# A change to a kernel

A Trainium2 kernel in Tile. Each change is traced through the code before it is run; then its result is given, and at the end why.

## The inputs

From the reference program:

~~~python
D_MODEL = 1024
BATCH = 1
SEQ = 512
DEPTH = 1
PLE_DIM = 256
MIX_WIDTH = D_MODEL
ATTN_WIDTH = MIX_WIDTH // 2
SGU_WIDTH = MIX_WIDTH - ATTN_WIDTH
HEAD_DIM = 64
N_ATTN_HEADS = ATTN_WIDTH // HEAD_DIM
N_SGU_GROUPS = 4
SGU_GROUP_DIM = SGU_WIDTH // N_SGU_GROUPS
SGU_CHUNK = 128
DILATION_PAIRS = ((128, 1), (512, 4), (2048, 16))
QBLK = 128
D_FF = ((8 * D_MODEL + 3 * 256 - 1) // (3 * 256)) * 256
PROJ_COLS = 3 * ATTN_WIDTH + 2 * SGU_WIDTH
EPS = 1e-6
NEG = -1e30
DEPTH_2 = 2
N_MIXERS = 2
N_A_LAYERS = (DEPTH_2 + 1) // 2
N_B_LAYERS = DEPTH_2 // 2
Q_BLOCK = 128
SB_HEADS = 16
SB_HEAD_DIM = D_MODEL // SB_HEADS
DSA_HEADS = 16
DSA_LATENT = 128
DSA_V_DIM = D_MODEL // DSA_HEADS
IDX_HEADS = 8
IDX_DIM = 64
TOPK_MAX = 256
DSA_IN = DSA_HEADS * DSA_LATENT + DSA_LATENT + IDX_HEADS * IDX_DIM + IDX_DIM + IDX_HEADS
NUM_BUCKETS = 32
MAX_DISTANCE = 128
FFN_DIM = 2816
CONV_W = 3
RMS_EPS = 1e-6
NEG_2 = -1e30
_drawn_inputs = setup_inputs
def setup_inputs(seed=0):
    out = dict(first_inputs(seed))
    for name, value in second_inputs(seed + 1).items():
        if name != "x":
            out[name + "_2"] = value
    return out
def setup_inputs(seed=0):
    import zlib
    import numpy as np
    out = dict(_drawn_inputs(seed))
    spreads = {}
    factors = {'sgu_ln_g': 3.478,
     'sgu_ln_b': 6.822,
     'b_pe_gate': 8.0,
     'ada_b_2': 6.372,
     'norm_mix_2': 6.356,
     'norm_ffn_2': 4.896,
     'dsa_q_norm_2': 8.0,
     'dsa_k_norm_2': 8.0,
     'rel_bias_2': 5.067,
     'ffn_conv_b_2': 8.0}
    for name, (base, spread) in spreads.items():
        noise = np.random.default_rng([zlib.crc32(name.encode()), seed]).standard_normal(out[name].shape)
        drawn = base * np.exp(spread * noise) if base else spread * noise
        out[name] = __import__('jax').numpy.asarray(drawn.astype(out[name].dtype))
    for name, factor in factors.items():
        out[name] = (out[name] * factor).astype(out[name].dtype)
    return out
~~~

## The kernel

This version passes the check below. Parts that the changes do not touch are left out, as marked.

~~~python
import itertools
import math
from contextlib import ExitStack
import concourse.bass as bass
import concourse.tile as tile
from concourse import mybir
F32 = mybir.dt.float32
F32R = mybir.dt.float32r
BF16 = mybir.dt.bfloat16
AF = mybir.ActivationFunctionType
ALU = mybir.AluOpType
PSUM = bass.MemoryType.PSUM
P = 128
S = 512
NB = S // P
D = 1024
KD = D // P
DFF = 2816
KF = DFF // P
EPS = 1e-6
NEG = -1e30
SENT = -3.0e38
TOPK = 128
AH, SBH, DH, IH = 8, 16, 16, 8
UNIT = 1024
BANKS = {"mm": 3, "sc": 2, "po": 1}
COLS = {}
# ... lines 28 to 37 left out
NCOLS = _n
def t5_buckets():
    out = []
    for n in range(S):
        if n < 16:
            out.append(n)
        else:
            v = 16 + int(math.log(n / 16) / math.log(128 / 16) * 16)
            out.append(min(v, 31))
    return out
class K:
    def __init__(self, tc, a, stop=99):
        self.tc, self.nc, self.a, self.stop = tc, tc.nc, a, stop
        self.n = 0
        self.turn = 0
        self.last = None
    def t(self, pool, shape, dt=F32, tag="t", bufs=None):
        self.n += 1
        return pool.tile(list(shape), dt, name=f"{tag}_{self.n}", tag=tag, bufs=bufs)
    def order(self, on):
        self.last = [] if on else None
    def queue(self, ins):
        if self.last is not None:
            for before in self.last:
                self.tc.add_manual_dep(ins.ins, before.ins.name,
                                       mybir.DependencyInfo(mybir.DependencyClass.NoSync, mybir.DependencyReason.DATA),
                                       reason="issue order")
            self.last = [ins]
    def matmul(self, *args, **kw):
        self.queue(self.nc.tensor.matmul(*args, **kw))
    def transpose(self, *args):
        self.queue(self.nc.tensor.transpose(*args))
    def unit(self, src, widths=(512, 512), eng=None):
        nc = self.nc
        n, raw = sum(widths), src
        if src is not self.first:
            raw = self.t(self.wp, [P, UNIT], F32, "raw", bufs=4)
            nc.sync.dma_start(raw[:, :n], src[:, :n])
        out, c = [], 0
        for w in widths:
            hi = self.t(self.wp, [P, 512], F32R, "whi", bufs=7)
            lo = self.t(self.wp, [P, 512], F32R, "wlo", bufs=7)
            nc.scalar.copy(hi[:, :w], raw[:, c:c + w])
            (eng or nc.vector).tensor_sub(lo[:, :w], raw[:, c:c + w], hi[:, :w].bitcast(F32))
            out.append((hi, lo))
            c += w
        return out
    def mm3(self, out, wh, wl, xh, xl, start, stop):
        mm = self.matmul
        mm(out, wl, xh, start=start, stop=False)
        mm(out, wh, xh, start=False, stop=False)
        mm(out, wh, xl, start=False, stop=stop)
# ... lines 90 to 104 left out
    def slabs(self, pss, parts, xs, m=P, per=4, ks=None, n=None):
        for _ in self.slab_steps(pss, parts, xs, m, per, ks, n):
            pass
    def slab_steps(self, pss, parts, xs, m=P, per=4, ks=None, n=None):
        n = n or len(xs)
        pause = False
        for k in range(n) if ks is None else ks:
            xh, xl = xs[k]
            s = slice(k % per * m, k % per * m + m)
            for ps, w in zip(pss, parts):
                if pause:
                    yield
                pause = True
                hi, lo = w[k // per]
                self.mm3(ps, hi[:, s], lo[:, s], xh, xl, k == 0, k == n - 1)
    def tokmajor(self, pss, srcs, xs):
        for _ in self.tok_steps(pss, srcs, xs):
            pass
    def tok_steps(self, pss, srcs, xs):
        w = []
        for k in range(KD):
            xh, xl = xs(k) if callable(xs) else xs[k]
            if k % 2 == 0:
                w = self.unit(srcs[k // 2])
            hi, lo = w[k % 2]
            for tb in range(NB):
                ts = slice(tb * P, (tb + 1) * P)
                self.mm3(pss[tb], xh[:, ts], xl[:, ts], hi, lo, k == 0, k == KD - 1)
                if (k, tb) != (KD - 1, NB - 1):
                    yield
    def bank(self, tag):
        return self.t(self.pp, [P, S], F32, tag, bufs=BANKS[tag])
    def any_ps(self):
        self.turn = (self.turn + 1) % 5
        return self.bank("sc" if self.turn > 2 else "mm")
    def mm_ps(self):
        return self.bank("mm")
    def sc_ps(self):
        return self.bank("sc")
    def tr_ps(self):
        return self.t(self.pp, [P, 2, S], F32, "tt", bufs=1)[:, 0, :]
    def four(self):
        return [self.bank("mm"), self.bank("mm"), self.bank("mm"), self.bank("po")]
    def add_square(self, acc, src, pool=None, tag="acc", eng=None):
        if acc is None:
            return self.square(src, self.t(pool or self.sp, [P, S], F32, tag, bufs=1))
        (eng or self.nc.gpsimd).tensor_add(acc, acc, self.square(src))
        return acc
    def square(self, src, out=None):
        sq = self.t(self.sp, [P, S], F32, "sq", bufs=2) if out is None else out
        self.nc.scalar.activation(sq, src, AF.Square)
        return sq
    def rsqrt(self, x, tag="rc", bufs=3, scale=1.0, pool=None):
# ... lines 158 to 160 left out
        nc.vector.tensor_single_scalar(i, x.bitcast(mybir.dt.int32), 1, op=ALU.logical_shift_right)
        nc.vector.tensor_scalar(i, i, -1.0, float(0x5F3759DF), op0=ALU.mult, op1=ALU.add)
        y = i.bitcast(F32)
        t = self.t(self.sp, [P, 16], F32, "rst", bufs=2)[:, :n]
        for k in range(3):
            z = self.t(pool or self.sp, [P, n], F32, tag, bufs=bufs) if k == 2 else y
            nc.vector.tensor_mul(t, y, y)
            nc.vector.scalar_tensor_tensor(t, t, -0.5, x, op0=ALU.mult, op1=ALU.mult)
            nc.vector.scalar_tensor_tensor(z, t, 1.5, y, op0=ALU.add, op1=ALU.mult)
        if scale != 1.0:
            nc.vector.tensor_scalar(z, z, scale, None, op0=ALU.mult)
        return z
    def stats(self, src, ones, out=None):
        rc = self.norm_cols(src, ones)
        return rc, self.norm_rows(rc, out)
    def norm_cols(self, src, ones):
        nc = self.nc
        pc = self.tr_ps()
        for tb in range(NB):
            self.matmul(pc[:, tb:tb + 1], src[:, tb * P:(tb + 1) * P], ones[:, 0:1], start=True, stop=True)
        ms = self.t(self.sp, [P, NB], F32, "ms", bufs=2)
        nc.vector.tensor_scalar(ms, pc[:, :NB], EPS, None, op0=ALU.add)
        rc = self.t(self.sp, [P, NB], F32, "rc", bufs=3)
        nc.gpsimd.tensor_tensor(rc, ms, self.mhalf[:, :NB], op=ALU.pow)
        return rc
    def norm_rows(self, rc, out=None):
# ... lines 187 to 193 left out
        if out == "bc":
            R = self.t(self.cp, [P, D], F32, "bc", bufs=1)[:, :S]
        else:
            R = self.t(self.sp, [P, S], F32, "R", bufs=1) if out is None else out
        nc.vector.tensor_copy(R, pb)
        return R
    def split(self, src, i, kind="h", pool=None):
        pool = pool or self.xp
        hi = self.t(pool, [P, S], F32R, f"{kind}h{i}", bufs=1)
        lo = self.t(pool, [P, S], F32R, f"{kind}l{i}", bufs=1)
        self.nc.scalar.copy(hi, src)
        self.nc.vector.tensor_sub(lo, src, hi.bitcast(F32))
        return hi, lo
    def split_scaled(self, src, col, i, kind="h", pool=None):
        pool = pool or self.xp
        tags = (f"hl{2 * i}", f"hl{2 * i + 1}") if kind == "hl" else (f"{kind}h{i}", f"{kind}l{i}")
        hi, lo = (self.t(pool, [P, S], F32R, tag, bufs=1) for tag in tags)
        self.x3 = self.nc.scalar.activation(hi, src, AF.Copy, scale=col)
        self.nc.vector.scalar_tensor_tensor(lo, src, col, hi.bitcast(F32), op0=ALU.mult, op1=ALU.subtract)
        return hi, lo
    def col(self, name, i=0):
        c = COLS[name] + i
        return self.consts[:, c:c + 1]
    def build(self):
        tc, nc, a = self.tc, self.nc, self.a
        with ExitStack() as ctx:
            cp = ctx.enter_context(tc.tile_pool(name="const", bufs=1))
            self.wp = ctx.enter_context(tc.tile_pool(name="w", bufs=1))
            self.xp = ctx.enter_context(tc.tile_pool(name="x", bufs=1))
            self.sp = ctx.enter_context(tc.tile_pool(name="small", bufs=1))
            self.dp = ctx.enter_context(tc.tile_pool(name="dram", bufs=1, space=bass.MemoryType.DRAM))
            self.pp = ctx.enter_context(tc.tile_pool(name="banks", bufs=1, space=PSUM))
            self.cp = cp
            X = [self.t(self.xp, [P, S], F32, f"X{k}") for k in range(KD)]
# ... lines 228 to 235 left out
            self.ident = self.t(cp, [P, P], F32, "ident")
            nc.gpsimd.memset(self.ident, 0.0)
            nc.gpsimd.affine_select(self.ident, self.ident, pattern=[[-1, P]], compare_op=ALU.not_equal,
                                    fill=1.0, base=0, channel_multiplier=1)
            self.ones1k = self.t(cp, [P, 1], F32, "ones1k")
# ... lines 241 to 249 left out
            self.ada = iter(())
            self.mod = [self.t(cp, [P, 48], F32, f"mod{l}") for l in range(2)]
            self.A = [self.t(cp, [P, KD], F32, f"A{b}") for b in range(4)]
            self.bsh = [self.t(cp, [P, 4], F32, f"bsh{b}") for b in range(4)]
            X, M, R = self.mixer_a(X, raw)
            if self.stop == 1:
                for k in range(KD):
                    self.post(X, M, R, k)
                return self.dump(X)
# ... lines 259 to 272 left out
    def dump(self, X):
        for k in range(KD):
            self.nc.sync.dma_start(self.a["out"][:, k], X[k])
    def mixer_a(self, X, raw):
        tc, nc, a = self.tc, self.nc, self.a
        xs = []
        def take(k):
            if k > 1:
                nc.sync.dma_start(X[k], a["x"][:, k])
            xs.append(self.split_scaled(X[k], self.col("ln_pre_mix", k), k))
            return xs[k]
        with ExitStack() as ctx:
            mp = ctx.enter_context(tc.tile_pool(name="mixa", bufs=1))
            gctx = ctx.enter_context(ExitStack())
            pm2 = gctx.enter_context(tc.tile_pool(name="gate", bufs=1))
# ... lines 288 to 290 left out
            row = self.t(self.cp, [P, D], F32, "bc", bufs=1)[:1]
            nc.gpsimd.dma_start(row, a["c"])
            silu = nc.scalar.activation(row, row, AF.Silu)
            self.tc.add_manual_dep(silu.ins, self.x3.ins.name, mybir.DependencyInfo(mybir.DependencyClass.NoSync, mybir.DependencyReason.DATA), reason="issue order")
            self.c_row = self.dp.tile([1, D], F32, name="c_row", tag="c_row")
            nc.gpsimd.dma_start(self.c_row, row)
            acc = None
            for k in range(KD):
                acc = self.add_square(acc, X[k])
            rc0, R0 = self.stats(acc, self.ones1k)
            pv = self.four()
            self.tokmajor(pv, [w0[8 + i] for i in range(4)], xs)
            V = []
# ... lines 304 to 308 left out
            nc.scalar.dma_start(wmT, a["wsT"])
            nc.gpsimd.affine_select(wmT, wmT, pattern=[[0, 4], [1, P]], compare_op=ALU.is_ge, fill=0.0,
                                    base=0, channel_multiplier=-1)
            bsr = self.t(pm2, [1, 512], F32, "bsr")
# ... lines 313 to 326 left out
            lnr = self.t(pm2, [P, 16], F32, "lnr")
            nc.vector.tensor_scalar(lnr, mv[:, :, 1], EPS, None, op0=ALU.add)
            lnr2 = self.rsqrt(lnr, "lnr2", 1, pool=pm2)
            pr = self.sc_ps()
# ... lines 331 to 334 left out
            RB = self.t(pm2, [P, 4, P], F32, "RB")
            nc.scalar.copy(RB, pr.rearrange("p (g i) -> p g i", g=4))
            for tb in range(NB):
                for g in range(4):
                    gs, c = slice(g * P, (g + 1) * P), tb * 4 + g
                    nc.vector.tensor_scalar(zt[tb][:, gs], zt[tb][:, gs], mv[:, c, 0:1], lnr2[:, c:c + 1],
                                            op0=ALU.subtract, op1=ALU.mult)
            sacc, ms = None, [None] * 8
            for g in range(4):
# ... lines 344 to 353 left out
                nc.vector.scalar_tensor_tensor(m.rearrange("p (b i) -> p b i", b=NB),
                                               pmx.rearrange("p (b i) -> p b i", b=NB), self.col("sgu_ln_g"),
                                               RB[:, g:g + 1, :].to_broadcast([P, NB, P]), op0=ALU.mult, op1=ALU.add)
                nc.vector.tensor_mul(u, u, m)
                ms[4 + g] = self.split_scaled(u, self.col("sgu_out_norm", g), 4 + g, "m", mp)
                sacc = self.add_square(sacc, u, mp, "sacc")
            dist, base = self.dilated_bias(pm2, mp)
            gctx.close()
            at = ctx.enter_context(tc.tile_pool(name="atta", bufs=1))
# ... lines 363 to 365 left out
            def project(i, j):
                ps = self.mm_ps()
                yield from self.slab_steps([ps], [self.unit(w0[12 + 2 * i + j])], xs)
                if j == 0:
                    self.stack_q(qs[i % 2], ps, -0.125, R0)
                else:
                    ks[i] = self.stack_k(at, ps, R0)
            bias = {}
            def block(h, qb):
                if qb == 0:
                    bias[h] = self.t(at, [P, S], F32, "Bt", bufs=1)
                    nc.vector.scalar_tensor_tensor(bias[h], dist, 2.0 ** (-8.0 * (h + 1.0) / AH), base, op0=ALU.mult, op1=ALU.add)
                L = (qb + 1) * P
                ps = self.sc_ps()
                self.stacked(ps, qs[h // 2 % 2], ks[h // 2], h % 2, qb)
                sb = self.t(at, [P, S], F32, "sb", bufs=2)
                nm = self.t(at, [P, 1], F32, "nm", bufs=3)
                nc.vector.tensor_tensor_reduce(sb[:, :L], ps[:, :L], bias[h][:, S - L:], scale=1.0,
                                               scalar=3.0e38, op0=ALU.add, op1=ALU.min, accum_out=nm)
                return self.softmax(at, sb, nm, L, -1.0)
            def av(i, A):
                o, tr, mul = self.av(at, A, lambda kb, h: V[kb][:, (2 * i + h) * 64:(2 * i + h + 1) * 64], nc.scalar.copy)
                def end():
                    if i < 2:
                        ms[i] = self.split_scaled(o, self.col("attn_out_norm", i), i, "m", mp)
                    else:
                        ms[i] = self.split_scaled(o, self.col("attn_out_norm", i), i, "hl")
                    aacc[0] = self.add_square(aacc[0], o)
                return tr, mul, end
            M, macc = [], None
# ... lines 396 to 426 left out
            for n in range(8):
# ... lines 428 to 434 left out
                nc.vector.tensor_add(M[n], M[n], m)
                macc = self.add_square(macc, M[n], eng=nc.vector if n == 7 else None)
                if n:
                    nc.scalar.mul(M[n - 1], M[n - 1], self.col("ln_post_mix", n - 1))
            nc.scalar.mul(M[7], M[7], self.col("ln_post_mix", 7))
        _, R = self.stats(macc, self.ones1k, out="bc")
        return X, M, R
    def attend(self, pairs, block, av, filler, budget, ahead=0):
        A = None
# ... lines 444 to 446 left out
        for i in range(-1, pairs):
# ... lines 448 to 463 left out
            A = nxt
# ... lines 465 to 467 left out
    def stack_q(self, out, src, scale, R=None):
        nc = self.nc
        if R is not None:
            f = self.t(self.sp, [P, S], F32, "sq", bufs=2)
            nc.vector.scalar_tensor_tensor(f, src, scale, R, op0=ALU.mult, op1=ALU.mult)
            src, scale = f, 1.0
        for h in range(2):
            hs, other = slice(h * 64, h * 64 + 64), slice(64 - h * 64, 128 - h * 64)
            nc.scalar.activation(out[hs, h, :], src[hs], AF.Copy, scale=scale)
            nc.vector.scalar_tensor_tensor(out[other, h, :], src[hs], scale, out[hs, h, :].bitcast(F32),
                                           op0=ALU.mult, op1=ALU.subtract)
    def stack_k(self, pool, src, R=None):
        nc = self.nc
# ... lines 481 to 485 left out
        for h in range(2):
            hs, other = slice(h * 64, h * 64 + 64), slice(64 - h * 64, 128 - h * 64)
            nc.scalar.copy(k[hs, h, 0, :], src[hs])
            nc.vector.tensor_sub(k[hs, h, 1, :], src[hs], k[hs, h, 0, :].bitcast(F32))
            nc.sync.dma_start(k[other, h].bitcast(F32), k[hs, h].bitcast(F32))
        return k
    def stacked(self, ps, q, k, h, qb, stop=True):
        n = max((qb + 1) * P, 256)
        for j in (1, 0):
            self.matmul(ps[:, :n], q[:, h, qb * P:(qb + 1) * P], k[:, h % k.shape[1], j, :n], start=j == 1, stop=stop and j == 0)
    def post(self, X, M, R, k):
        self.nc.vector.tensor_mul(M[k], M[k], R)
        self.nc.vector.tensor_add(X[k], X[k], M[k])
    def dilated_bias(self, pool, keep):
        nc = self.nc
        dist = self.t(keep, [P, S], F32, "dist")
        nc.gpsimd.iota(dist, pattern=[[-1, S]], base=S - P, channel_multiplier=1, allow_small_or_imprecise_dtypes=True)
        cnt = self.t(pool, [P, S], F32, "cnt")
        nc.vector.memset(cnt, 0.0)
        nc.vector.tensor_scalar(cnt, dist, 128.0, None, op0=ALU.is_le)
        for r in (4, 16):
            eq = self.t(pool, [P, S], F32, "eq", bufs=1)
            di = self.t(pool, [P, S], mybir.dt.int32, "di", bufs=1)
            nc.gpsimd.iota(di, pattern=[[-1, S]], base=S, channel_multiplier=1)
            nc.vector.tensor_single_scalar(di, di, r - 1, op=ALU.bitwise_and)
            nc.vector.tensor_copy(eq, di)
# ... lines 512 to 514 left out
        t2 = self.t(pool, [P, S], F32, "lt2")
        nc.vector.tensor_scalar(base, cnt, 0.0, 1e30, op0=ALU.is_equal, op1=ALU.mult)
        for c in (2, 3):
            nc.vector.tensor_scalar(t2, cnt, float(c), -math.log(c), op0=ALU.is_equal, op1=ALU.mult)
            nc.vector.tensor_add(base, base, t2)
        nc.gpsimd.affine_select(base, base, pattern=[[-1, S]], compare_op=ALU.is_ge, fill=1e30,
                                base=S - P, channel_multiplier=1)
        return dist, base
    def softmax(self, pool, sb, nm, L, sign):
        nc = self.nc
        e = self.t(pool, [P, L], F32, f"A{L}", bufs=4)
        den = self.t(pool, [P, 1], F32, "den", bufs=3)
        nc.scalar.activation(e, sb[:, :L], AF.Exp, bias=nm, scale=sign, accum_out=den)
        rd = self.t(pool, [P, 1], F32, "rd", bufs=2)
        nc.vector.reciprocal(rd, den)
        nc.vector.tensor_scalar(e, e, rd, None, op0=ALU.mult)
        return e
    def av(self, pool, A, V, copy):
        nc = self.nc
        out, at = self.bank("po"), {}
        def tr(kb):
            n = S - kb * P
            pt = self.t(self.pp, [P, 2, S], F32, "tt", bufs=1)
            for h in range(2):
                for qb in range(kb, NB):
                    self.transpose(pt[:, h, (qb - kb) * P:(qb - kb + 1) * P], A[h][qb][:, kb * P:(kb + 1) * P], self.ident)
            at[kb] = self.t(pool, [P, 2, S], F32, "AT", bufs=2)
            if copy is None:
                nc.vector.tensor_copy(at[kb][:, 0, :n], pt[:, 0, :n])
                nc.scalar.copy(at[kb][:, 1, :n], pt[:, 1, :n])
            else:
                copy(at[kb][:, :, :n], pt[:, :, :n])
        def mul(kb):
            for h in range(2):
                self.matmul(out[h * 64:h * 64 + 64, kb * P:], V(kb, h), at[kb][:, h, :S - kb * P], start=kb == 0, stop=kb == NB - 1)
        return out, tr, mul
    def ffn_a(self, X, M, R):
        tc, nc, a = self.tc, self.nc, self.a
        acc, xs = None, []
        with tc.tile_pool(name="ffn", bufs=1) as fp:
            ps = self.four()
            w = self.units([a["w_gate_up"][i] for i in range(4)])
            for k in range(KD):
                self.post(X, M, R, k)
                xs.append(self.split_scaled(X[k], self.col("ln_pre_ffn", k), k))
            self.slabs(ps, w, xs)
            for k in range(KD):
                acc = self.add_square(acc, X[k])
            _, R = self.stats(acc, self.ones1k)
            self.ada = (step for l in range(2) for step in self.ada_steps(l))
            hs = []
            for n in range(KF):
                if n > 1:
                    for j in range(2):
                        ps.append(self.any_ps())
                        self.slabs(ps[-1:], [self.unit(a["w_gate_up"][2 * n + j])], xs)
                        self.step()
                pg, pu = ps[:2]
                ps = ps[2:]
                g = self.t(fp, [P, S], F32, "g", bufs=2)
                nc.vector.tensor_mul(g, pg, R)
                nc.scalar.activation(g, g, AF.Silu)
                u = self.t(fp, [P, S], F32, "u", bufs=2)
                nc.vector.tensor_mul(u, pu, R)
                nc.gpsimd.tensor_mul(g, g, u)
                hs.append(self.split(g, n, "H", fp))
            es = []
            for k in range(2):
                e = self.t(self.sp, [P, S], F32, "sq", bufs=2)
                nc.scalar.dma_start(e, a["p"][:, k])
                hi = self.t(fp, [P, S], F32R, "g", bufs=2)
                lo = self.t(fp, [P, S], F32R, "u", bufs=2)
                nc.scalar.copy(hi, e)
                nc.vector.tensor_sub(lo, e, hi.bitcast(F32))
                es.append((hi, lo))
            M, macc = [], None
            for n in range(8):
                ps = self.down(a["w_down"][n], hs)
                macc = self.add_square(macc, ps, eng=nc.vector if n == 7 else None)
                M.append(self.t(self.xp, [P, S], F32, f"hh{n}", bufs=1))
                nc.scalar.mul(M[n], ps, self.col("ln_post_ffn", n))
                self.step(3 if n < 6 else n == 6)
            _, R = self.stats(macc, self.ones1k, out="psum")
            E = []
            for n in range(8):
                if n % 4 == 0:
                    w = self.unit(a["w_pe_proj"][n // 4], (512, 512))
                ps = self.bank("sc" if n % 2 else "mm")
                hi, lo = w[n % 4 // 2]
                c = n % 2 * 256
                self.slabs([ps], [[(hi[:, c:], lo[:, c:])]], es)
                e = self.t(fp, [P, S], F32, f"Hh{n}", bufs=1)
                nc.scalar.copy(e, ps)
                E.append(e)
            ps = self.four()
            w = self.units([a["w_pe_gate"][i] for i in range(4)])
            xs = []
            for k in range(KD):
                self.post(X, M, R, k)
                xs.append(self.split(X[k], 8 + k, "H", fp))
            if self.stop == 2:
                return "stop"
            self.begin()
            for n in range(8):
                if n == 0:
                    self.slabs(ps, w, xs)
                elif n > 3:
                    ps = [self.mm_ps()]
                    self.slabs(ps, [self.unit(a["w_pe_gate"][n])], xs)
                g = self.t(fp, [P, S], F32, "g", bufs=2)
                nc.scalar.activation(g, ps.pop(0), AF.Sigmoid, bias=self.col("b_pe_gate", n))
                nc.vector.tensor_mul(g, g, E[n])
                nc.vector.tensor_add(X[n], X[n], g)
                self.finish(X, n, 0)
                self.step(n < 6)
    def down(self, src, hs):
        ps = self.any_ps()
        w = self.unit(src[:, :1024]) + self.unit(src[:, 1024:2048]) + self.unit(src[:, 2048:], (512, 256))
        self.slabs([ps], [w], hs)
        return ps
    def broadcast_row(self, src):
        cb = self.t(self.cp, [P, D], F32, "bc", bufs=1)
        self.nc.sync.dma_start(cb, src)
        return cb
    def step(self, n=1):
        for _ in range(n):
            next(self.ada, None)
    def dots(self, jobs):
        nc, raw = self.nc, None
        for i, (src, row, out) in enumerate(jobs):
            raw = self.t(self.wp, [P, D], F32, "ada", bufs=1)
            nc.sync.dma_start(raw, src)
            yield
            self.tc.keep_in_program_order(
                nc.vector.tensor_tensor_reduce(raw, raw, row, scale=1.0, scalar=0.0, op0=ALU.mult, op1=ALU.add, accum_out=out))
    def ada_steps(self, l):
        nc, a = self.nc, self.a
        crow = bass.AP(tensor=self.c_row.tensor, offset=self.c_row.offset, ap=[[0, P], [1, D]])
        cb = self.broadcast_row(crow)
        mod = self.mod[l]
        c = COLS[f"ada_b{l}"]
        def columns(f0, f1):
            yield from self.dots([(a["ada_w"][l, f], cb, mod[:, f:f + 1]) for f in range(f0, f1)])
            nc.vector.tensor_add(mod[:, f0:f1], mod[:, f0:f1], self.consts[:, c + f0:c + f1])
        yield from columns(0, 40)
        for j, norm in enumerate(("norm_mix", "norm_ffn")):
            cn = COLS[f"{norm}{l}"]
            nc.vector.scalar_tensor_tensor(self.A[2 * l + j], mod[:, 24 * j + 8:24 * j + 16], 1.0, self.consts[:, cn:cn + KD],
                                           op0=ALU.add, op1=ALU.mult)
        for _ in range(3):
            yield
        pt = self.tr_ps()
        self.transpose(pt[:40, :P], mod[:, :40], self.ident)
        rows = self.t(self.sp, [P, S], F32, "sq", bufs=2)[:40, :P]
        nc.scalar.copy(rows, pt[:40, :P])
        flat = self.dp.tile([40, P], F32, name=f"mods{l}", tag=f"mods{l}")
        nc.sync.dma_start(flat, rows)
        for j in range(2):
            b = 2 * l + j
            sh = self.broadcast_row(bass.AP(tensor=flat.tensor, offset=flat.offset + 24 * j * P, ap=[[0, P], [1, D]]))
            yield from self.dots([(a["w_first"][b, i], sh, self.bsh[b][:, i:i + 1]) for i in range(4)])
        cb = self.broadcast_row(crow)
        yield from columns(40, 48)
    def begin(self):
        self.acc, self.xd = None, []
    def finish(self, X, n, b):
        self.xd.append(self.split_scaled(X[n], self.A[b][:, n:n + 1], n))
        self.acc = self.add_square(self.acc, X[n])
    def residual(self, X, n, ps, l, gate, b):
        self.nc.vector.scalar_tensor_tensor(X[n], ps, self.mod[l][:, gate * 8 + n:gate * 8 + n + 1], X[n],
                                            op0=ALU.mult, op1=ALU.add)
        if b < 4:
            self.finish(X, n, b)
        else:
            self.nc.sync.dma_start(self.a["out"][:, n], X[n])
    def enter(self, X, b, ws):
        nc = self.nc
        pss = [self.bank("mm"), self.bank("mm"), self.bank("sc"), self.bank("po")]
        w = self.units(ws)
        self.slabs(pss, w, self.xd, ks=range(0, 2))
        rc = self.norm_cols(self.acc, self.ones1k)
        self.slabs(pss, w, self.xd, ks=range(2, 3))
        R = self.norm_rows(rc)
        self.slabs(pss, w, self.xd, ks=range(3, KD))
        def slab(i, out=None, raw=False):
            u = self.t(self.sp, [P, S], F32, "sq", bufs=2) if out is None else out
            nc.vector.tensor_mul(u, pss[i], R)
            if raw:
                return u, self.bsh[b][:, i:i + 1]
            nc.scalar.activation(u, u, AF.Identity, bias=self.bsh[b][:, i:i + 1])
            return u
        mod, sh = self.mod[b // 2], 24 * (b % 2)
        def operand(pool, tag):
            xs = []
            for k in range(KD):
                hi = self.t(self.xp, [P, S], F32R, f"hh{k}", bufs=1)
                lo = self.t(self.xp, [P, S], F32R, f"hl{k}", bufs=1)
                f = self.t(pool, [P, S], F32, tag(k), bufs=1)
                (nc.gpsimd if k % 4 else nc.vector).tensor_mul(f, X[k], R)
                nc.vector.tensor_scalar(f, f, self.A[b][:, k:k + 1], mod[:, sh + k:sh + k + 1], op0=ALU.mult, op1=ALU.add)
                nc.scalar.copy(hi, f)
                nc.vector.tensor_sub(lo, f, hi.bitcast(F32))
                xs.append((hi, lo))
            return xs
        return slab, operand
    def project(self, X, src, ms, l, gate, b):
        state = {}
        def start(k):
            if not state:
                state.update(ps=[self.mm_ps() for _ in range(3)], w=self.units([src[i] for i in range(3)]), k=0)
            for j in range(state["k"], k):
                yield from self.slab_steps(state["ps"], state["w"], ms, ks=[j], n=KD)
                yield
            state["k"] = k
        def early():
            yield from start(KD - 2)
            state["ps"].append(self.sc_ps())
            state["w"].append(self.unit(src[3]))
            yield from self.slab_steps(state["ps"][3:], state["w"][3:], ms, ks=range(KD - 2), n=KD)
            yield
            yield from start(KD - 1)
        def rest():
            self.begin()
            ps, w = state["ps"], state["w"]
            self.slabs(ps, w, ms, ks=range(state["k"], KD))
            for n in range(KD):
                if not ps:
                    ps = [self.mm_ps()]
                    self.slabs(ps, [self.unit(src[n])], ms)
                self.residual(X, n, ps.pop(0), l, gate, b)
        return early, rest
    def mixer_sb(self, X):
        tc, nc, a = self.tc, self.nc, self.a
        with tc.tile_pool(name="sb", bufs=1) as mp:
            w = a["sb_w_in"]
            slab, operand = self.enter(X, 0, [w[8 + i] for i in range(4)])
            identb = self.t(mp, [P, P], BF16, "identb")
            nc.vector.tensor_copy(identb, self.ident)
            dmask = self.t(mp, [P, S], F32, "keep", bufs=2)[:, :P]
            nc.vector.memset(dmask, 0.0)
            nc.gpsimd.affine_select(dmask, dmask, pattern=[[-1, P]], compare_op=ALU.is_gt, fill=NEG, base=0, channel_multiplier=1)
            dmaskb = self.t(mp, [P, P], BF16, "dmaskb")
            nc.vector.tensor_copy(dmaskb, dmask)
            zero = self.t(mp, [P, 1], F32, "zero")
            nc.vector.memset(zero, 0.0)
            V = [self.t(mp, [P, 1024], F32, f"v{tb}") for tb in range(NB)]
            qs, ks = [self.t(mp, [P, 2, S], F32R, f"qs{b}") for b in range(2)], {}
            def take(i, j, src):
                if j == 0:
                    self.stack_q(qs[i % 2], src, 0.125)
                else:
                    ks[i] = self.stack_k(mp, src)
# ... lines 767 to 770 left out
            def values(half, pv):
                yield from self.tok_steps(pv, [w[4 * half + i] for i in range(4)], xs)
                for tb in range(NB):
                    nc.scalar.copy(V[tb][:, half * 512:(half + 1) * 512], pv[tb])
            ms = []
            def block(h, qb):
                L = (qb + 1) * P
# ... lines 778 to 784 left out
                nc.vector.tensor_tensor_scan(keep[:, :L][:, ::-1], keep[:, :L][:, ::-1], zero.to_broadcast([P, L]), 1.0,
                                             op0=ALU.mult, op1=ALU.add)
                nc.gpsimd.tensor_mul(beta[:, :L - 1], beta[:, :L - 1], keep[:, 1:L])
                return beta
            def av(i, A):
                o, tr, mul = self.av(mp, A, lambda kb, h: V[kb][:, (2 * i + h) * 64:(2 * i + h + 1) * 64], None if i == 7 else nc.vector.tensor_copy)
                def end():
                    if i < 6:
                        ms.append(self.split(o, i, "m", mp))
                        return
                    m = self.t(mp, [P, 2, 2, S], F32R, "k", bufs=2)
                    nc.scalar.copy(m[:, 0, 0, :], o)
                    nc.vector.tensor_sub(m[:, 0, 1, :], o, m[:, 0, 0, :].bitcast(F32))
                    ms.append((m[:, 0, 0, :], m[:, 0, 1, :]))
                return tr, mul, end
            def filler():
                tt = self.t(self.pp, [P, 2, S], F32, "tt", bufs=1)
                yield from values(1, [tt[:, 0, :], tt[:, 1, :], self.bank("po"), self.mm_ps()])
                yield
                for i in range(2, 8):
                    for j in (1, 0):
                        pq = self.mm_ps()
                        yield from self.slab_steps([pq], [self.unit(w[8 + 2 * i + j])], xs)
                        take(i, j, pq)
                        yield
                yield from early()
            for _ in values(0, [self.mm_ps(), self.mm_ps(), self.mm_ps(), self.sc_ps()]):
                pass
            early, rest = self.project(X, a["sb_w_out"], ms, 0, 2, 1)
            self.attend(SBH // 2, block, av, filler(), (38, 18, 15, 19, 14, 17, 11, 10, 12))
            rest()
    def ffn_conv(self, X, l):
        tc, nc, a = self.tc, self.nc, self.a
        with tc.tile_pool(name="ffn", bufs=1) as fp:
            w = a["ffn_w_up"][l]
            cc = self.t(fp, [P, 4, 44], F32, "conv")
            nc.sync.dma_start(cc, a["conv"][l])
            slab, operand = self.enter(X, 2 * l + 1, [w[i] for i in range(4)])
            xs = operand(fp, lambda k: f"Hh{14 + k}")
            hs = []
            for n in range(KF):
                ys = []
                for j in range(2):
                    if n < 2:
                        ps = slab(2 * n + j)
                    else:
                        ps = self.any_ps()
                        self.slabs([ps], [self.unit(w[2 * n + j])], xs)
                        self.step(n > 3)
                    f = j * KF + n
                    y = self.t(fp, [P, S], F32, "gu"[j], bufs=2)
                    tap = [cc[:, t, f:f + 1] for t in range(3)]
                    nc.scalar.activation(y, ps, AF.Identity, bias=cc[:, 3, f:f + 1], scale=tap[2])
                    for d in (1, 2):
                        nc.vector.scalar_tensor_tensor(y[:, d:], ps[:, :S - d], tap[2 - d], y[:, d:], op0=ALU.mult, op1=ALU.add)
                    ys.append(y)
                g, u = ys
                nc.scalar.activation(g, g, AF.Silu)
                nc.gpsimd.tensor_mul(g, g, u)
                hs.append(self.split(g, n, "H", fp))
            self.begin()
            for n in range(8):
                ps = self.down(a["ffn_w_down"][l, n], hs)
                self.step(2)
                self.residual(X, n, ps, l, 5, 2 * l + 2)
    def mixer_dsa(self, X):
        tc, nc, a = self.tc, self.nc, self.a
        with ExitStack() as ctx:
            Tw = self.Tw
            mp = ctx.enter_context(tc.tile_pool(name="dsa", bufs=1))
            w = a["dsa_w_in"]
            slab, operand = self.enter(X, 2, [w[i] for i in range(4)])
            xs = operand(mp, lambda k: f"q{8 + k}")
            lat = slab(0, self.t(mp, [P, S], F32, "q13"))
            def index_query(i, u, bias):
                q = self.t(mp, [P, 2, S], F32R, f"v{i}")
                for h in range(2):
                    hs, other = slice(h * 64, h * 64 + 64), slice(64 - h * 64, 128 - h * 64)
                    nc.scalar.activation(q[hs, h, :], u[hs], AF.Identity, bias=bias[hs])
                    nc.vector.scalar_tensor_tensor(q[other, h, :], u[hs], bias[hs], q[hs, h, :].bitcast(F32),
                                                   op0=ALU.add, op1=ALU.subtract)
                return q
            qi = [index_query(i, *slab(1 + i, raw=True)) for i in range(3)]
            pq = self.mm_ps()
            self.slabs([pq], [self.unit(w[4])], xs)
            q = self.t(mp, [P, 2, S], F32R, "v3")
            self.stack_q(q, pq, 1.0)
            qi.append(q)
            pk = self.mm_ps()
            self.slabs([pk[:72]], [self.unit(w[5], (288, 288))], xs, m=72)
            ki = self.t(mp, [P, 1, 2, S], F32R, "AT", bufs=2)
            for h in range(2):
                hs = slice(h * 64, h * 64 + 64)
                nc.scalar.copy(ki[hs, 0, 0, :], pk[0:64])
                if h == 0:
                    nc.vector.tensor_sub(ki[hs, 0, 1, :], pk[0:64], ki[hs, 0, 0, :].bitcast(F32))
                else:
                    nc.scalar.copy(ki[hs, 0, 1, :], ki[0:64, 0, 1, :].bitcast(F32))
            wiT = self.t(mp, [P, S], F32, "Th", bufs=2)[:IH]
            nc.scalar.mul(wiT, pk[64:72], IH ** -0.5)
            pw = self.tr_ps()
            for qb in range(NB):
                self.transpose(pw[:, qb * IH:(qb + 1) * IH], wiT[:, qb * P:(qb + 1) * P], self.ident[:IH, :IH])
            wi = self.t(mp, [P, NB, IH], F32, "wi")
            nc.vector.tensor_copy(wi, pw[:, :NB * IH].rearrange("p (b h) -> p b h", b=NB))
            work, left = [None] * NB, {}
            def index(qb, h):
                L = (qb + 1) * P
                if h == 0:
# ... lines 894 to 899 left out
                if h == 0:
                    nc.vector.tensor_scalar(isc[:, :L], r[:, :L], wi[:, qb, 0:1], None, op0=ALU.mult)
                else:
                    nc.vector.scalar_tensor_tensor(isc[:, :L], r[:, :L], wi[:, qb, h:h + 1], isc[:, :L],
                                                   op0=ALU.mult, op1=ALU.add)
                if h == IH - 1:
                    nc.gpsimd.affine_select(isc[:, L - P:L], isc[:, L - P:L], pattern=[[-1, P]], compare_op=ALU.is_ge,
                                            fill=NEG, base=0, channel_multiplier=1)
                    left[qb] = TOPK // 8
            def rounds(n):
                for _ in range(n):
                    if not left:
                        return
                    qb = max(left, key=lambda q: left[q] * (q + 3))
                    left[qb] -= 1
                    if not left[qb]:
                        del left[qb]
                    L = (qb + 1) * P
                    m8 = self.t(mp, [P, 8], F32, "m8", bufs=8)
                    nc.vector.max(m8, work[qb][:, :L])
                    nc.vector.match_replace(work[qb][:, :L], m8, work[qb][:, :L], SENT)
# ... lines 921 to 923 left out
            def query(h):
                pq = self.mm_ps()
                yield from self.slab_steps([pq], [self.unit(w[6 + h], eng=nc.gpsimd)], xs)
                q = self.t(mp, [P, S], F32, f"q{h}")
                nc.scalar.copy(q, pq)
                Q.append(q)
            def norms(h, n=4):
                rows = self.t(self.sp, [P, S], F32, "R", bufs=1)
                for j in range(n):
# ... lines 933 to 935 left out
                    self.matmul(pn[js], ones32, sq, start=True, stop=True)
                    nc.scalar.copy(rows[js], pn[js])
                yield
                yield
# ... lines 940 to 942 left out
                ms_ = self.t(mp, [P, NB, n], F32, f"qms{n}", bufs=2)
                nc.vector.tensor_scalar(ms_, pt.rearrange("p (b j r) -> p b j r", b=NB, j=4)[:, :, :n, 0], EPS, None, op0=ALU.add)
                r_ = self.rsqrt(ms_.rearrange("p b j -> p (b j)"), f"rq{h}", 1, 128.0 ** -0.5, mp)
                neg = self.t(mp, [P, NB * n], F32, f"rn{h}")
                nc.vector.tensor_scalar(neg, r_, -1.0, None, op0=ALU.mult)
                inv = self.t(mp, [P, NB * n], F32, f"ri{h}")
                nc.vector.reciprocal(inv, r_)
                for j in range(n):
                    rq.append([x.rearrange("p (b j) -> p b j", b=NB)[:, :, j] for x in (r_, neg, inv)])
            V = []
            def ahead():
# ... lines 954 to 969 left out
                kn.append(self.t(mp, [P, S], F32, "kn"))
                nc.vector.scalar_tensor_tensor(kn[0], lat, gg, Rk, op0=ALU.mult, op1=ALU.mult)
                for tb in range(NB):
                    V.append(self.t(mp, [P, 1024], F32, f"v{tb}"))
                for half in range(2):
                    for tb in range(NB):
                        ts = slice(tb * P, (tb + 1) * P)
                        ps = self.mm_ps()
                        self.mm3(ps, lh[:, ts], ll[:, ts], wu[half][0], wu[half][1], True, True)
                        nc.scalar.copy(V[tb][:, half * 512:(half + 1) * 512], ps)
                        yield
                        next(norm, None)
# ... lines 982 to 989 left out
            ll = self.t(mp, [P, S], F32R, "q15")
            nc.scalar.copy(lh, lat)
            nc.vector.tensor_sub(ll, lat, lh.bitcast(F32))
            kn, steps = [], ahead()
# ... lines 994 to 1010 left out
            for qb in range(NB):
                L = (qb + 1) * P
# ... lines 1013 to 1015 left out
                else:
                    pk_ = work[qb]
                    nc.vector.tensor_scalar(pk_[:, :L], work[qb][:, :L], SENT, NEG, op0=ALU.not_equal, op1=ALU.mult)
                nc.gpsimd.affine_select(pk_[:, L - P:L], pk_[:, L - P:L], pattern=[[-1, P]], compare_op=ALU.is_ge,
                                        fill=NEG, base=0, channel_multiplier=1)
                pick[qb] = pk_
            ms = []
            def biases():
                for h in range(DH):
                    th = self.t(mp, [P, S], F32, "Th", bufs=2)
                    nc.sync.dma_start(th, bass.AP(tensor=Tw.tensor, offset=Tw.offset + h * 1024, ap=[[1, P], [1, S]]))
                    for qb in range(NB):
                        L = (qb + 1) * P
                        bm = self.t(mp, [P, S], F32, "sb", bufs=4)
                        nc.scalar.activation(bm[:, :L], th[:, :L][:, ::-1], AF.Copy, scale=rq[h][2][:, qb:qb + 1])
                        nc.gpsimd.tensor_add(bm[:, :L], bm[:, :L], pick[qb][:, :L])
                        yield bm
            bias = biases()
            bms = [next(bias) for _ in range(2)]
            def block(h, qb):
                L = (qb + 1) * P
                ps = self.sc_ps()
                self.matmul(ps[:, :L], Q[h][:, qb * P:(qb + 1) * P], kn[:, :L], start=True, stop=True)
                r, neg, inv = (x[:, qb:qb + 1] for x in rq[h])
                bm = bms.pop(0)
                nm = self.t(mp, [P, 1], F32, "nm", bufs=4)
                nc.vector.tensor_tensor_reduce(bm[:, :L], ps[:, :L], bm[:, :L], scale=1.0, scalar=SENT,
                                               op0=ALU.add, op1=ALU.max, accum_out=nm)
                nc.vector.tensor_scalar(nm, nm, neg, None, op0=ALU.mult)
                bms.extend(itertools.islice(bias, 1))
                return self.softmax(mp, bm, nm, L, r)
            def av(i, A):
                o, tr, mul = self.av(mp, A, lambda kb, h: V[kb][:, (2 * i + h) * 64:(2 * i + h + 1) * 64], nc.scalar.copy)
                def end():
                    hi = self.t(mp, [P, S], F32R, f"q{2 * i}")
                    lo = self.t(mp, [P, S], F32R, f"q{2 * i + 1}")
                    nc.scalar.copy(hi, o)
                    nc.vector.tensor_sub(lo, o, hi.bitcast(F32))
                    ms.append((hi, lo))
                return tr, mul, end
            def filler():
                norm = iter(())
                for h in range(10, 16):
                    for _ in query(h):
                        yield
                        next(norm, None)
                    yield
                    if h in (11, 13, 15):
                        norm = norms(h, 4 if h == 11 else 2)
                for _ in early():
                    yield
                    next(norm, None)
# ... lines 1068 to 1070 left out
    def rel_bias(self, pool):
        nc, a = self.nc, self.a
        rb = self.t(self.cp, [DH, 32], F32, "rb")
        nc.gpsimd.dma_start(rb, a["rel_bias"])
        row = self.t(pool, [P, 2, S], F32, "AT", bufs=2).rearrange("p a b -> p (a b)")[:DH]
        b = t5_buckets()
# ... lines 1077 to 1083 left out
        for v, x0, x1 in runs:
            nc.gpsimd.tensor_copy(row[:, x0:x1], rb[:, v:v + 1].to_broadcast([DH, x1 - x0]))
        self.Tw = self.dp.tile([DH, 1024], F32, name="Tw", tag="Tw")
        nc.gpsimd.dma_start(self.Tw, row)
def lay_out(i):
    import numpy as np
    def c(x):
        return np.ascontiguousarray(x)
    def fm(w):
        k, n = w.shape
        return c(w.reshape(k // P, P, n // P, P).transpose(2, 1, 0, 3).reshape(n // P, P, k))
    def tm(w):
        m = w.shape[1] // 512
        return c(w.reshape(4, 2, P, m, 512).transpose(3, 0, 2, 1, 4).reshape(4 * m, P, 1024))
    def pairs(a, b):
        return c(np.stack([fm(a), fm(b)], 1).reshape(-1, P, a.shape[0]))
    def cols(v):
        return v.reshape(-1, P).T
    i = {k: np.asarray(v) for k, v in i.items()}
    o = {}
    o["x"] = c(i["x"][0].T.reshape(KD, P, S).transpose(1, 0, 2))
    o["p"] = c(i["p"][0, 0].T.reshape(2, P, S).transpose(1, 0, 2))
    w = i["w_in"][0]
# ... lines 1107 to 1119 left out
    w = i["dsa_w_in_2"][0]
    last = w[:, 2688:2760].reshape(KD, P, 72).transpose(1, 0, 2).reshape(1, P, 576)
    last = np.concatenate([last, np.zeros((1, P, 448), np.float32)], 2)
    o["dsa_w_in"] = c(np.concatenate([fm(w[:, 2048:2176]), fm(w[:, 2176:2688]), last, fm(w[:, :2048])]))
# ... lines 1124 to 1148 left out
def kernel(_stop=99, **inputs):
# ... lines 1150 to 1154 left out
    for name, v in lay_out(inputs).items():
        arrays[f"in_{name}"] = v
        args[name] = nc.dram_tensor(f"in_{name}", v.shape, mybir.dt.from_np(v.dtype), kind="ExternalInput").ap()
    args["out"] = nc.dram_tensor("out_x", (P, KD, S), F32, kind="ExternalOutput").ap()
# ... lines 1159 to 1164 left out
~~~

## The check

Each version is built for the chip and then run in the instruction-level simulator with its race detector on. The run must end, and the outputs must be finite and agree with the reference within bounds. A version can fail by a data race, a semaphore race, a deadlock, NaN or inf, wrong values, a read of memory that it has not written, or a refusal by the build. The simulator fills memory that was never written with NaN and refuses most reads of bytes that still belong to an earlier tile. Tile gives a tile its slot at its first write; tiles of one tag take their slots in the order in which the code first writes them, while other ready work may be reordered; a deadlock over slots is found when the kernel is built.

## Change 1, to the kernel above

~~~diff
--- before.py
+++ after.py
@@ -626,7 +626,6 @@
                 nc.vector.tensor_mul(g, g, E[n])
                 nc.vector.tensor_add(X[n], X[n], g)
                 self.finish(X, n, 0)
-                self.step(n < 6)
     def down(self, src, hs):
         ps = self.any_ps()
         w = self.unit(src[:, :1024]) + self.unit(src[:, 1024:2048]) + self.unit(src[:, 2048:], (512, 256))
@@ -679,7 +678,7 @@
         self.acc, self.xd = None, []
     def finish(self, X, n, b):
         self.xd.append(self.split_scaled(X[n], self.A[b][:, n:n + 1], n))
-        self.acc = self.add_square(self.acc, X[n])
+        self.acc = self.add_square(self.acc, X[n], eng=self.nc.vector if n == KD - 1 else None)
     def residual(self, X, n, ps, l, gate, b):
         self.nc.vector.scalar_tensor_tensor(X[n], ps, self.mod[l][:, gate * 8 + n:gate * 8 + n + 1], X[n],
                                             op0=ALU.mult, op1=ALU.add)
@@ -710,10 +709,10 @@
                 hi = self.t(self.xp, [P, S], F32R, f"hh{k}", bufs=1)
                 lo = self.t(self.xp, [P, S], F32R, f"hl{k}", bufs=1)
                 f = self.t(pool, [P, S], F32, tag(k), bufs=1)
-                (nc.gpsimd if k % 4 else nc.vector).tensor_mul(f, X[k], R)
-                nc.vector.tensor_scalar(f, f, self.A[b][:, k:k + 1], mod[:, sh + k:sh + k + 1], op0=ALU.mult, op1=ALU.add)
-                nc.scalar.copy(hi, f)
-                nc.vector.tensor_sub(lo, f, hi.bitcast(F32))
+                shift = mod[:, sh + k:sh + k + 1]
+                nc.vector.scalar_tensor_tensor(f, X[k], self.A[b][:, k:k + 1], R, op0=ALU.mult, op1=ALU.mult)
+                nc.scalar.activation(hi, f, AF.Identity, bias=shift)
+                nc.vector.scalar_tensor_tensor(lo, f, shift, hi.bitcast(F32), op0=ALU.add, op1=ALU.subtract)
                 xs.append((hi, lo))
             return xs
         return slab, operand
@@ -845,7 +844,7 @@
             self.begin()
             for n in range(8):
                 ps = self.down(a["ffn_w_down"][l, n], hs)
-                self.step(2)
+                self.step(3 if n < 7 else 1)
                 self.residual(X, n, ps, l, 5, 2 * l + 2)
     def mixer_dsa(self, X):
         tc, nc, a = self.tc, self.nc, self.a
~~~

### Trace

1. The diff, hunk by hunk.
 - `ffn_a`, last loop: `self.step(n < 6)` goes, so fewer `next(self.ada)` calls. Tags involved: `ada`, `bc`, `tt`, `sq`, `mods{l}`; tiles `mod0`, `mod1`, `A*`, `bsh*`.
 - `finish`: the add into `acc` runs on `nc.vector` for n = 7.
 - `operand`: `f` becomes X·A·R without the shift; `hi` comes from an `Identity` activation with bias `shift`; `lo` from one vector instruction. Tags `hh{k}`, `hl{k}`, `tag(k)`.
 - `ffn_conv`, down loop: `self.step(2)` becomes `self.step(3 if n < 7 else 1)`.

2. Length of the generator. `columns(0, 40)` yields once per job in `dots`, so 40 times. `for _ in range(3): yield` adds 3. The two `dots` over `w_first` add 4 each, so 8. `columns(40, 48)` adds 8. One layer has 59 yields, and two have 118. Code after yield m runs on call m + 1, and a layer's tail runs in the same call that reaches the next layer's first yield.

3. Calls spent in `ffn_a`. The gate/up loop calls `self.step()` for n = 2..21, j = 0, 1: 40 calls. The down loop has `self.step(3 if n < 6 else n == 6)`: 18 + 1 + 0 = 19. The sum is 59. The removed line gave 6 more for n = 0..5. So the earlier version left `ffn_a` at 65 and this one leaves it at 59.

4. Is layer 0 served well enough at 59? `A[0]` and `A[1]` are written after yield 40, on call 41, and `finish(X, n, 0)` runs after all 59. `bsh[0]` takes yields 44 to 47, complete on call 48; `bsh[1]` takes 48 to 51, complete on call 52. The gate of `mixer_sb` is `mod[0]` columns 16 to 23, complete on call 41. Column 47 has been fetched by the 59th yield, but its `tensor_tensor_reduce` and the bias add for columns 40 to 47 wait for call 60. Their reader is `residual(..., l, 5, ...)` in `ffn_conv` with l = 0, after that function's own steps. Layer 0 closes.

5. Does a half-finished job across `mixer_sb` hurt? The pending `raw` sits in tag `ada`, used by `dots` alone, and `cb` sits in `bc`. The earlier version also paused with a job pending there (layer 1, column 5), holding the same two tags. The printed part of `mixer_sb` asks for neither tag. No slot conflict appears in the printed lines.

6. Calls in `ffn_conv`, l = 0. In the projection loop `self.step(n > 3)` lies in the branch for n ≥ 2; `range(True)` gives one call, so n = 4..21 and j = 0, 1 give 36. The running total is 59 + 36 = 95. The down loop then gives 3 × 7 + 1 = 22, ending at 117. The earlier version ended at 65 + 36 + 16 = 117 too. The total is preserved; the total on the way is not.

7. Which calls must precede the first `residual`? It runs `self.finish(X, n, b)` with b = 2·0 + 2 = 2, which runs `self.split_scaled(X[n], self.A[b][:, n:n + 1], n)`. `A[2]` is written only by `nc.vector.scalar_tensor_tensor(self.A[2 * l + j], mod[:, 24 * j + 8:24 * j + 16], ...)` with l = 1, j = 0. That follows layer 1's 40th yield, the generator's yield 59 + 40 = 99, so it is emitted on call 100.

8. The down loop by hand. At n = 0, `self.step(3 if n < 7 else 1)` makes the total 95 + 3 = 98, and then `self.residual(X, 0, ...)` runs. Call 98 stops at layer 1's yield 39: column 38 is being fetched, column 39 has not been requested, and the `tensor_add` of the biases has not been emitted. `A[2]` has had no write, yet both `self.x3 = self.nc.scalar.activation(hi, src, AF.Copy, scale=col)` and the vector instruction for `lo` read its column 0. At n = 1 the total is 101, so `A[2]` exists by then; n = 7 reaches 117. The earlier version had 65 + 36 + 2 = 103 at n = 0, three beyond the need. So exactly one trip, n = 0, reads ahead of the writer.

9. Could the scheduler repair that by moving the write forward? Dependences follow the order in which the code traces the accesses: the later write is a write after this read, so it is held behind it. Is there another writer? `self.A` is created in `build` as four separate tiles `A0` to `A3`, with no fill in the printed lines, and layer 0 writes only indices 0 and 1. Nothing printed puts bytes into `A2` earlier.

10. Could unseen calls make up the two? `attend` is partly left out, as are `mixer_sb` and `build`; a `step` inside them would shift the count. The printed parts contain none on this path, and the moved 6 calls balance exactly without any. The verdict rests on the printed calls.

11. The `operand` hunk. Is the arithmetic kept? Formerly f = X·R·A + shift, hi = round(f), lo = f − hi. Now f = X·A·R, hi = round(f + shift), lo = (f + shift) − hi: the same up to rounding. The Trainium skill's ScalarE page gives `func(scale * in + bias)` with a `[128,1]` pointer operand, so the bias is legal. All vector operands start at partition 0, so the skill's VectorE rule on two SBUF inputs in different quadrants is not touched. For b = 2, `mod[1]` columns 0 to 7 are complete by call 100 and are read after 117. `f` has no other reader. This closes.

12. The `finish` hunk. `KD - 1` is 7; `acc` has existed since n = 0, where `acc is None` takes the square directly. The vector add reads and writes the same SBUF tile as the seven before it, and Tile tracks that chain across engines. This closes.

13. Later needs at 117 calls: `bsh[2]` takes layer 1's yields 44 to 47, complete on call 59 + 48 = 107, and `bsh[3]` on call 111. `A[3]` comes with `A[2]` on call 100. Layer 1's columns 40 to 47 finish on call 119, the second call in the next `ffn_conv`. All are in time.

14. Weighing. The only fault found is the read of `A[2]` column 0 at n = 0 of the first down loop, two calls before its writer is emitted. It is fixed by program order and holds on every schedule. The tile has no bytes and no slot from a write at that point, so the expected first sign is a refused read of unwritten memory, ahead of any NaN carried into the output. What remains open is only an unseen `step` in the left-out lines.

Verdict before the run: it reads memory that it has not written, or goes out of bounds (chance of passing: 9 in 100).

### Result

The version read memory that it had not written, or went out of bounds.

~~~text
RuntimeError: Attempt to read data for sbuf tensor A2_21_106 (id: 26) accessed memory that's uninitialized
~~~

## Trying a fix

Step 8, resting on step 7, found this fault: the message's sbuf tensor `A2` is `self.A[2]`, read by `finish` at n = 0 after 98 calls, while its only writer is traced on call 100. The suffix `21_106` and id 26 only label the tile.

~~~diff
--- before.py
+++ after.py
@@ -845,5 +845,5 @@
             for n in range(8):
                 ps = self.down(a["ffn_w_down"][l, n], hs)
-                self.step(3 if n < 7 else 1)
+                self.step(5 if n == 0 else 3 if n < 6 else 1)
                 self.residual(X, n, ps, l, 5, 2 * l + 2)
     def mixer_dsa(self, X):
~~~

The first down trip now reaches 95 + 5 = 100 calls, so `A[2]` is written before `residual` reads it. The sum 5 + 15 + 2 = 22 keeps the total at 117. Call 103, with its transpose and `bc` row, falls at n = 1 and uses no new tile. There is no margin for a miscount, and the deferred column 47 or the rewritten `operand` might hide a second fault, but their traced order looks sound. Chance of passing: 88 in 100.

The patched version passed the check.

The run confirms that five calls on the first down trip cure the fault; the patched version was not run on a chip. Nothing of the change is taken back, only its even pacing. By the printed calls 100 leaves none to spare; an unseen `step` in the left-out lines would shift that count. Two or more extra `step` calls in `ffn_a` should also do. "uses no new tile" is false: that call traces `tr_ps()`, an `sq` tile and the DRAM tile `mods1`, with no new SBUF or PSUM tag. The hunks in `finish` and `operand` were not tested alone.

## Why change 1 failed

The deciding rule comes from the code: a generator emits nothing until it is advanced, and the trace order fixes what a read sees. Before the change, the six calls of `self.step(n < 6)` at the end of `ffn_a` carried the count past the writer before the first `residual`, though nothing tied the two together. A chip would be harmed too (not run): the scale would be whatever bytes lay there.

The trace in hindsight. The forecast was right, and step 8 decided it with the count of step 7. One loose count: step 12 says the vector add follows "the seven before it", but `acc` has six adds before n = 7 (n = 1 to 6) and one square that only writes; the finding is untouched. The other counts hold: 59, 118, 95, 117, 107, 111 and 119. Step 10 rested on left-out lines, and the message settles that no unseen `step` wrote `A2` in time. It also bears out step 9, that nothing filled the tile earlier. Steps 11 and 12 are not tested by the failure itself, though the patched version keeps both edits and passes.

To carry over. When a change moves `step` calls that advance a generator emitting writes, count the calls reached before each reader, not just the final total: here 117 matched while the first `residual` came two calls too early.
